# A change to a kernel

A Trainium2 kernel in raw Bass. Each change is traced through the code before it is run; then its result is given, and at the end why.

## The inputs

From the reference program:

~~~python
D_MODEL = 1024
BATCH = 1
SEQ = 256
DEPTH = 2
GRID_W = 64
CTX_LEN = 256
HEAD_DIM = 64
ROPE_THETA = 10000.0
Q_BLOCK = 128
EPS = 1e-6
B_WIDTH = D_MODEL // 4
B_GROUPS = 4
B_GROUP_DIM = B_WIDTH // B_GROUPS
POOL_WINDOWS = (2, 4, 8, 16)
A_WIDTH = D_MODEL - B_WIDTH
A_Q_HEADS = A_WIDTH // HEAD_DIM
A_KV_HEADS = A_Q_HEADS // 3
A_GROUP = A_Q_HEADS // A_KV_HEADS
A_KV_WIDTH = A_KV_HEADS * HEAD_DIM
A_IN_WIDTH = A_WIDTH + 2 * A_KV_WIDTH + B_WIDTH
D_CH = D_MODEL // 4
C_QK_DIM = HEAD_DIM
C_V_DIM = 2 * HEAD_DIM
C_WIDTH = D_MODEL - D_CH
C_HEADS = C_WIDTH // C_V_DIM
CONV_WIDTH = 31
C_IN_WIDTH = 3 * C_WIDTH + 2 * D_CH
FFN_HIDDEN = -(-8 * D_MODEL // (3 * 256)) * 256
ALPHA = (2.0 * DEPTH) ** 0.25
BETA = (8.0 * DEPTH) ** -0.25
F32 = jnp.float32
N_MEM = 256
N_MIXERS = 2
D_MIX = D_MODEL
ML_HEADS = 4
ML_HEAD_DIM = 192
ML_WIDTH = ML_HEADS * ML_HEAD_DIM
ML_CHUNK = 64
RG_WIDTH = 768
RG_BLOCKS = 8
RG_BLOCK_DIM = RG_WIDTH // RG_BLOCKS
RG_CONV = 4
RG_C = 8.0
def setup_inputs(seed=0):
    out = dict(first_inputs(seed))
    for name, value in second_inputs(seed + 1).items():
        if name != "x":
            out[name + "_2"] = value
    return out
def setup_inputs(seed=0):
    import zlib
    import numpy as np
    out = dict(_drawn_inputs(seed))
    spreads = {}
    factors = {'ab_q_gain': 8.0,
     'ab_k_gain': 8.0,
     'ab_pool_scale': 8.0,
     'cd_lambda_q1': 4.581,
     'cd_lambda_k1': 8.0,
     'cd_lambda_q2': 8.0,
     'cd_lambda_k2': 8.0,
     'cd_subln_gain': 8.0,
     'cd_conv_b': 8.0,
     'cd_conv_ln_g': 8.0,
     'cd_conv_ln_b': 8.0,
     'ada_b': 4.349,
     'mlstm_norm_g_2': 8.0,
     'rglru_conv_b_2': 7.358,
     'rglru_b_a_2': 22.698,
     'rglru_b_x_2': 8.0,
     'ln1_b_2': 3.363,
     'peer_w_q_2': 7.512,
     'peer_subkeys_2': 7.503,
     'peer_u_2': 8.0,
     'peer_v_2': 7.542,
     'ln2_b_2': 3.558}
    for name, (base, spread) in spreads.items():
        noise = np.random.default_rng([zlib.crc32(name.encode()), seed]).standard_normal(out[name].shape)
        drawn = base * np.exp(spread * noise) if base else spread * noise
        out[name] = __import__('jax').numpy.asarray(drawn.astype(out[name].dtype))
    for name, factor in factors.items():
        out[name] = (out[name] * factor).astype(out[name].dtype)
    return out
~~~

## The kernel

This version passes the check below. Parts that the changes do not touch are left out, as marked.

~~~python
import math
from contextlib import ExitStack
import numpy as np
import concourse.bass as bass
from concourse import mybir
ALU = mybir.AluOpType
ACT = mybir.ActivationFunctionType
F32 = mybir.dt.float32
F32R = mybir.dt.float32r
BF16 = mybir.dt.bfloat16
U32 = mybir.dt.uint32
AX_X = mybir.AxisListType.X
P = 128
D = 1024
T = 256
KD = D // P
# ... lines 17 to 44 left out
def const_layout():
    at, off = {}, 0
    for name, n in (("ident", P), ("mean_d", P), ("mean_64", P), ("mean_128", P), ("mean_192", P), ("mean_192_half", 2 * P), ("mean_256", P),
# ... lines 48 to 52 left out
def param_layout():
# ... lines 54 to 58 left out
    for n in range(4):
        names += [(f"ln{n}{k}", KD) for k in ("g1", "b1", "g2", "b2")]
# ... lines 61 to 178 left out
        self.eng, self.sem, self.n = eng, sem, 0
# ... lines 180 to 209 left out
def program(nc, a, out, spread_rows):
    ctx = ExitStack()
    with ctx:
        def sb(name, shape, dt=F32):
            return ctx.enter_context(nc.sbuf_tensor(name, shape, dt))
        def sem(name):
            return ctx.enter_context(nc.semaphore(name))
# ... lines 217 to 228 left out
        cols = sb("cols", [P, 128])
        neg_lam = sb("neg_lam", [P, 1])
        eps_col = sb("eps_col", [P, 2])
        arena = sb("arena", [P, 24064])
# ... lines 233 to 235 left out
        ps = ctx.enter_context(nc.psum_tensor("ps", [P, 8, 512], F32))
        wide = ps[:, 0:4, :].rearrange("p b (c n) -> p (b c) n", c=2)
        pair = ps[:, 4:6, :]
        single = ps[:, 6:8, :]
        def const(name, rows=P, lo_row=0):
            lo, hi = C_AT[name]
            return consts[lo_row:lo_row + rows, lo:hi]
# ... lines 243 to 252 left out
        def over(v, n):
            return v.unsqueeze(1).to_broadcast([v.shape[0], n, v.shape[1]])
        PROJ, MIXED, WORK = 0, 13312, 18432
# ... lines 256 to 258 left out
        work = part(WORK, 5632)
# ... lines 260 to 295 left out
        best_key_f = rest(1024, 2 * PH, 2, TOPK)
        cand = rest(1536, 2, 2, TOPK * TOPK)
        left_keys = rest(2560, 2, TOPK * TOPK)
        top = rest(3072, PH, 2, TOPK)
        top_at = rest(3328, PH, 2, TOPK).bitcast(U32)
        half_at = [rest(3584 + i * 256, PH, 2, TOPK).bitcast(U32) for i in range(2)]
        half_at_f = [rest(4096 + i * 256, PH, 2, TOPK) for i in range(2)]
        picked = rest(4608, 2 * 4, TOPK, TOPK)
        picks = rest(6656, 3, 2, P)
# ... lines 305 to 310 stand in the diff
        def norm_var(h):
            return ps[:, 0 if h >= MH // 2 else 7, (h % 2) * T:(h % 2 + 1) * T]
        stage = {e: sem(f"{n}_stages") for e, n in (("p", "tensor"), ("a", "scalar"), ("v", "vector"), ("g", "gpsimd"))}
        loaded = sem("loaded")
        filled = [sem(f"slot{i}_filled") for i in range(R)]
        block_used = sem("block_used")
        later_kept = sem("later_memory_kept")
        mem_loaded, subk_loaded, rg_loaded = sem("mem_loaded"), sem("subkeys_loaded"), sem("rg_loaded")
        tile_out = [sem("even_tile_out"), sem("odd_tile_out")]
# ... lines 320 to 328 left out
        res_ready, ln_mean, ln_centred, ln_squared, ln_var, ln_scaled, ln_x, x_high = (sem(n) for n in (
            "res_ready", "ln_mean", "ln_centred", "ln_squared", "ln_var", "ln_scaled", "ln_x", "x_high"))
# ... lines 331 to 346 left out
            sem(n) for n in (
                "query_kept", "keys_scored", "best_of_half", "candidates_ready", "places_ready", "picked_products",
                "picks_shifted", "picks_exp", "picks_ready", "picks_turned", "picks_kept"))
        hot_ready = sem("hot_ready")
        hot_j_made = sem("hot_j_made")
        ada_rows, ada_turned = sem("ada_rows"), sem("ada_turned")
        g_ready, g_kept = sem("g_ready"), sem("g_kept")
        g_stored = [sem("g_stored0"), sem("g_stored1")]
        g_read = [sem("g_read0"), sem("g_read1")]
# ... lines 356 to 361 stand in the diff
            if beside(l, n):
                return 5 if (l, n) == (1, 4) else 7
            return 6 if (l, n) == (1, 2) else 2 + n % 2
        def beside(l, n):
            return (0, 4) <= (l, n) <= (1, 1) or (l, n) >= (1, 3)
        def ada_sum(l, n):
            return ps[:, ada_bank(l, n), 0:QUARTER]
        def ada_columns(l, n):
# ... lines 370 to 428 left out
        def _(sp):
# ... lines 430 to 453 left out
            def stream_peer(l):
# ... lines 455 to 458 left out
                def pair(j, b):
# ... lines 460 to 474 left out
                for j in range(PAIRS):
                    place.steps(sp, 1, 2, lambda _, par, b: pair(j, b))
# ... lines 477 to 486 left out
        def _(pool):
            chain = Chain(pool, chain_g)
            g_ = nc.gpsimd
            def pool_windows():
# ... lines 491 to 495 left out
                for s in range(2):
# ... lines 497 to 502 left out
                    inv = const("inv_count").rearrange("p (n t) -> p n t", n=2)
# ... lines 504 to 510 left out
            def causal():
                enter(pool, "mlstm")
                for h in range(MH):
                    for c in range(2):
                        pool.wait_ge(m_weight, 3 * h + c + 1)
                        w = work[:, (2 * (h % 2) + c) * T:(2 * (h % 2) + c + 1) * T]
# ... lines 517 to 519 left out
            def choose(l):
# ... lines 521 to 524 left out
                def sums(h):
# ... lines 526 to 528 left out
                    for t in range(2):
                        last = t_(cand[:, h % 2, t, :].rearrange("p (a b) -> p a b", a=TOPK),
                                  best[:, 2 * h, t, :].unsqueeze(2).to_broadcast(grid),
                                  best[:, 2 * h + 1, t, :].unsqueeze(1).to_broadcast(grid), ALU.add)
# ... lines 533 to 546 left out
            for l in (2, 3):
                if l == 3:
                    enter(pool, "project3")
                    pool.dma_start(work[0:RB, 2560:2560 + 2 * NRB * RB], a["rg_w"]).then_inc(rg_loaded, 16)
# ... lines 551 to 562 left out
        def _(pe):
            place = RingPlace()
            n_out = [0, 0]
            n_unit, n_ln, n_hid, n_mean, n_back, n_split, n_tile = [0], [0], [0], [0], [0], [0], [0]
            mm = nc.tensor.matmul
# ... lines 568 to 572 left out
            def ada_block(l, n, k, blk):
                if k == 0:
                    pe.wait_ge(ada_out, 6 * l + n - (0 if (0, 4) <= (l, n) <= (1, 1) else 1))
                for q in range(4):
                    last = mm(ada_sum(l, n)[32 * q:32 * (q + 1), :], cond_wide[:, k, :],
                              ring[:, blk[0], q * QUARTER:(q + 1) * QUARTER], start=(k == 0), stop=(k == KD - 1))
                last.then_inc(block_used, 1)
            def ada_turn(l, n):
                pe.wait_ge(ada_rows, 6 * l + n + 1)
                for c in range(2):
                    at = (n % 2) * QUARTER + c * P
                    last = mm(ada_columns(l, n)[:, 8 * c:8 * (c + 1)], ada_row[:, at:at + P], const("pick"),
                              start=True, stop=True)
                last.then_inc(ada_turned, 1)
            def ada(l):
# ... lines 588 to 590 left out
                def turn(n):
# ... lines 592 to 594 left out
                    for c in range(2):
                        at = (n % 2) * QUARTER + c * P
                        last = mm(pair[:, n % 2, 8 * c:8 * (c + 1)], ada_row[:, at:at + P], const("pick"),
                                  start=True, stop=True)
                    last.then_inc(ada_turned, 1)
                def one(n, par, b):
                    for k in range(KD):
                        wait_filled(b[k])
                        for q in range(4):
                            last = mm(ps[32 * q:32 * (q + 1), par, 0:QUARTER], cond_wide[:, k, :],
# ... lines 605 to 611 left out
            def x_ready(k):
                pe.wait_ge(ln_x, KD * (n_ln[0] - 1) + k + 1)
            def project(src, runs, fresh=False):
                for run, (_, n, t0, nt, form, width) in enumerate(runs):
                    def one(m, par, b):
# ... lines 617 to 623 left out
                        if form == FEATURES:
                            for k in range(KD):
                                if fresh and run == 0 and isinstance(m, int) and m == 0:
                                    x_ready(k)
                                last = mm(pair[0:width, par, 0:nt], w[:, k, :], src[:, k, t0:t0 + nt],
                                          start=(k == 0), stop=(k == KD - 1))
                        else:
                            for t in range(nt // P):
                                for k in range(KD):
                                    last = mm(pair[:, par, t * P:(t + 1) * P],
# ... lines 634 to 639 left out
            def means(name, ones, n, tiles):
                enter(pe, name)
                for i in range(tiles):
# ... lines 643 to 645 left out
                    mm(pair[:, i % 2, 0:n], const(ones), work[:, (i % 2) * 512:(i % 2) * 512 + n],
# ... lines 647 to 649 left out
            def project_early(l):
# ... lines 651 to 654 left out
                def product(n, b):
# ... lines 656 to 660 left out
                    for t in range(1 if form == FEATURES else nt // P):
                        for k in range(KD):
                            if l == 1 and n == 0:
                                pe.wait_ge(mod_ready, k + 1)
                            if form == FEATURES:
                                last = mm(pair[:, n % 2, 0:nt], w[:, k, :], hT[:, k, t0:t0 + nt],
                                          start=(k == 0), stop=(k == KD - 1))
                            else:
                                last = mm(pair[:, n % 2, t * P:(t + 1) * P],
# ... lines 670 to 672 left out
                def mean(i):
# ... lines 674 to 676 left out
                    mm(single[:, i % 2, :], const("mean_64"), work[:, (i % 2) * 512:(i % 2 + 1) * 512],
                       start=True, stop=True).then_inc(mean_ready, 1)
                def partner(i):
# ... lines 680 to 686 left out
                    mm(ps[:, i % 2, 0:T], const("rot"), proj[:, j, lat:lat + T],
                       start=True, stop=True).then_inc(turned_pos, 1)
                def conv_mean(i):
                    pe.wait_ge(conv_v if i == 0 else conv_a, 1 if i == 0 else 2)
                    for k in range(2):
                        last = mm(ps[:, 2 + i, 0:T], const("mean_256"), (squares if i else conved)[:, k, :],
# ... lines 693 to 713 left out
            def attend(l):
# ... lines 715 to 717 left out
                def scores(i):
# ... lines 719 to 721 left out
                    for r in range(2):
                        last = mm(scores_at(i, u["nk"])[:, r, :], u["q"][r], u["k"][r], start=True, stop=True)
                    last.then_inc(s_ready, 1)
                def turn(i):
# ... lines 726 to 731 left out
                    for half in range(1 if u["diff"] else 2):
                        for c in range(u["nk"] // P):
                            last = nc.tensor.transpose(pair[:, half, c * P:(c + 1) * P],
                                                       probs[:, i % 2, half, c * P:(c + 1) * P], const("ident"))
                    last.then_inc(t_ready, 1)
                def heads(i):
# ... lines 738 to 744 left out
                    for c in range(chunks):
                        for half in range(1 if u["diff"] else 2):
                            rows = slice(0, P) if u["diff"] else HALVES[half]
                            last = mm(ps[rows, 6, (i % 2) * P:(i % 2 + 1) * P], u["v"](c, half),
# ... lines 749 to 751 left out
                def norm_sums(v):
                    for h in range(MH):
                        dst = norm_var(h) if v else norm_means[:, h, :]
                        for i, (_, t) in enumerate(m_tiles(h, 0)):
                            src = norm_squares[:, t, :] if v else mixed[:, t, 0:T]
                            ones = const("mean_192_half")[:, (h % 2) * P:(h % 2 + 1) * P] if i else const("mean_192")
                            last = mm(dst, ones, src, start=(i == 0), stop=(i == 1))
                    last.then_inc(mn_p, 1)
                def later_memory(m, b):
# ... lines 761 to 766 left out
                    for c in range(1 if m < 2 else 2):
                        for k in range(KD):
                            if m < 2:
                                last = mm(ps[:, bank, 0:T], w[:, k, :], res[:, k, :], start=(k == 0), stop=(k == KD - 1))
                            else:
                                last = mm(ps[:, bank, c * P:(c + 1) * P], res[:, k, c * P:(c + 1) * P], w[:, k, :],
# ... lines 773 to 820 left out
            def accumulate(i, rhs, blk, rows, final):
                for m in range(KD):
                    if i == 0:
                        last = mm(wide[:, m, :], ring[0:rows, blk[0], m * P:(m + 1) * P], rhs,
                                  start=(m % 2 == 0), stop=False, skip_group_check=True)
                    else:
                        for p, (wp, rp) in enumerate(((0, 0), (0, 1), (1, 0))):
                            last = mm(wide[:, m, :], w_split[0:rows, blk[3], wp, m * P:(m + 1) * P],
# ... lines 829 to 833 left out
            def passes(dst, w, at, rhs, first, final, shared=False):
                for i, (wp, rp) in enumerate(((0, 0), (0, 1), (1, 0))):
                    last = mm(dst, w_split[:, w, wp, at:at + P], rhs[rp], start=(first and i == 0),
# ... lines 837 to 854 left out
                if hi == len(tiles):
                    n_tile[0] += len(tiles) - 1
                    norm(name)
            def norm(name, between=None):
                for k in range(KD):
                    pe.wait_ge(res_ready, KD * n_ln[0] + k + 1)
                    last = mm(pair[:, 0, 0:T], const("mean_d"), res[:, k, :], start=(k == 0), stop=(k == KD - 1))
                last.then_inc(ln_mean, 1)
                if between:
# ... lines 864 to 872 stand in the diff
                    for c in range(2):
                        for i, (hp, wp) in enumerate(((0, 0), (0, 1), (1, 0))):
                            last = mm(ps[:, 2 * r + c, :], h_split[:, ph, hp, r * P:(r + 1) * P],
                                      w_split[:, b[3], wp, c * 512:(c + 1) * 512],
                                      start=(first and i == 0), stop=(final and i == 2),
                                      skip_group_check=True)
                        if final and (r, c) != (1, 1):
                            last.then_inc(bank_ready, 1)
# ... lines 881 to 923 left out
            def turn_back(by_token):
                pe.wait_ge(rows_kept, 4 * (n_back[0] + 1))
                for m in range(KD):
                    for r in range(2):
                        last = nc.tensor.transpose(wide[:, m, r * P:(r + 1) * P], by_token[:, r, m * P:(m + 1) * P],
                                                   const("ident"))
# ... lines 930 to 932 left out
            def pool_mix():
                enter(pe, "pool")
                for s in range(2):
                    for n in range(2):
                        at = 10 * (T + 32) + (2 * s + n) * T
                        last = mm(ps[:, 4 + 2 * s + n, 0:T], param("pool_w", n * P, n=P), windows[:, at:at + T],
# ... lines 939 to 941 left out
            def gates():
                for g in range(2):
                    for k in range(KD):
                        if g == 0:
                            x_ready(k)
                        last = mm(ps[0:MH, g, 0:T], gate_w[:, k, g * MH:(g + 1) * MH], x[:, LAT, k, :],
                                  start=(k == 0), stop=(k == KD - 1))
                last.then_inc(gates_p, 1)
            def gate_columns():
                pe.wait_ge(gates_v, 2)
                for c in range(2):
                    last = mm(single[:, 0, c * MH:(c + 1) * MH], work[0:MH, 2048 + c * P:2048 + (c + 1) * P],
                              const("ident", MH)[:, 0:MH], start=True, stop=True)
                last.then_inc(gates_p, 1)
            def mlstm():
                enter(pe, "mlstm")
                def spread_rows(h):
                    if h >= 2:
                        pe.wait_ge(m_weight, 3 * (h - 1))
                    for i, at in enumerate((2304, 2560)):
                        last = mm(pair[:, h % 2, i * T:(i + 1) * T], const("head_rows", MH)[:, h * P:(h + 1) * P],
                                  work[0:MH, at:at + T], start=True, stop=True)
                    last.then_inc(m_cast, 1)
                def score(h):
                    if h >= 2:
                        pe.wait_ge(m_st, h - 1)
                    for c in range(2):
                        for i, ((rows, kt), (_, qt)) in enumerate(zip(m_tiles(h, 6), m_tiles(h, 0))):
                            last = mm(wide[:, 4 * (h % 2) + c, :], proj[rows, kt, c * P:(c + 1) * P],
                                      proj[rows, qt, 0:T], start=(i == 0), stop=(i == 1))
                    last.then_inc(m_score, 1)
                def sums(h):
# ... lines 974 to 977 left out
                    w = [work[:, (2 * (h % 2) + c) * T:(2 * (h % 2) + c + 1) * T] for c in range(2)]
                    for c in range(2):
                        mm(wide[:, 4 * (h % 2) + 2, :], proj[:, ta, c * P:(c + 1) * P], w[c],
                           start=(c == 0), stop=(c == 1))
                    for c in range(2):
                        mm(single[half, h % 2, 0:T], proj[:, tb, c * P + half.start:c * P + half.stop], w[c],
                           start=(c == 0), stop=(c == 1))
                    for c in range(2):
                        last = mm(wide[:, 4 * (h % 2) + 3, :], const("ones"), w[c], start=(c == 0), stop=(c == 1))
# ... lines 987 to 994 left out
            def rglru_gates(first):
                w = work[0:RB, 2560:2560 + 2 * NRB * RB].rearrange("p (g c) -> p g c", c=RB)
# ... lines 997 to 1001 left out
                for g in range(12) if first else range(12, 2 * NRB):
                    last = mm(rg_sum(g), w[:, g, :], proj[0:RB, g % NRB, T:2 * T], start=True, stop=True)
                last.then_inc(rg_p, 1)
            def peer(l):
# ... lines 1006 to 1009 left out
                def query(m, b):
# ... lines 1011 to 1013 left out
                    for k in range(KD):
                        last = mm(single[:, m % 2, 0:T], ring[:, b[0], k * P:(k + 1) * P], x[:, LAT, k, :],
                                  start=(k == 0), stop=(k == KD - 1))
                    last.then_inc(block_used, 1)
                def score(m):
# ... lines 1019 to 1021 left out
                    for t in range(2):
                        last = mm(ps[:, m % 4, t * P:(t + 1) * P], four[:, m % 4, t * P:(t + 1) * P], subk[:, m % 2, :],
# ... lines 1024 to 1033 left out
                def plain_in(u, blk):
# ... lines 1035 to 1037 left out
                    for k in range(KD):
                        last = mm(ps[:, 4 + u % 2, 0:T], ring[:, blk[0], k * P:(k + 1) * P], x[:, LAT, k, :],
# ... lines 1040 to 1050 left out
                def spread(s):
                    pe.wait_ge(hot_ready, U_SPREAD * lb + s + 1)
                    for half in range(2):
# ... lines 1054 to 1056 left out
                        for u in range(4):
                            for c in range(3):
                                last = mm(ps[:, bank, u * KEYS:(u + 1) * KEYS], hot_w[:, s % 2, c, :, 4 * half + u],
                                          hot_i[:, s % 2, 4 * half + u, :], start=(c == 0), stop=(c == 2))
                        last.then_inc(g_ready, 1)
                def turn_picks():
                    pe.wait_ge(k_pick, l - 1)
                    for t in range(2):
                        for i in range(3):
                            last = mm(single[:, t, i * P:(i + 1) * P], picks[:, i, t, :], const("ident"),
# ... lines 1067 to 1070 left out
                def first_query_and_input(b):
                    wait_filled(b[0])
                    wait_filled(b[1])
                    for k in range(KD):
                        x_ready(k)
                        query_last = mm(single[:, 0, 0:T], ring[:, b[0][0], k * P:(k + 1) * P], x[:, LAT, k, :],
# ... lines 1077 to 1079 left out
                        input_last = mm(ps[:, 4, 0:T], ring[:, b[1][0], k * P:(k + 1) * P], x[:, LAT, k, :],
# ... lines 1081 to 1161 left out
        def _(act):
            place = RingPlace()
            n_unit, n_ln, n_hid, n_sq, n_back, n_later = [0], [0], [0], [0], [0], [0]
# ... lines 1165 to 1167 left out
            def project(name, runs, at, done):
                done += first_block(name)
                for first, n, _, nt, _, width in runs:
                    def one(i):
                        for par in range(2):
# ... lines 1173 to 1176 left out
                            f(dst, pair[0:width, par, 0:nt], ACT.Copy).then_inc(tile_out[par], 1)
# ... lines 1178 to 1187 left out
            def project_rglru():
# ... lines 1189 to 1194 left out
                def decays(lo, hi):
                    for g in range(lo, hi):
                        f(a_[:, g, :], r[:, g, :], ACT.Exp,
                          scale=cols[0:RB, 24 + g:25 + g])
                        last = f(th[:, g, :], r[:, g, :], ACT.Tanh,
                                 scale=cols[0:RB, 32 + g:33 + g])
# ... lines 1201 to 1203 left out
                f(cols[0:RB, 16:24], cols[0:RB, 8:16], ACT.Exp, scale=-1.0).then_inc(rg_a, 1)
# ... lines 1205 to 1221 left out
                for half in range(2):
                    act.wait_ge(rg_v, 3 + half)
                    f(r[:, 4 * half:4 * half + 4, :], r[:, 4 * half:4 * half + 4, :], ACT.Sqrt).then_inc(rooted, 1)
            def project_early(l):
                enter(act, f"project{l}")
                for n, (j, _, nt, _) in enumerate(project_tiles(l)):
                    act.wait_ge(block_used, product_block(l, n) + 1)
                    f(proj[:, j, 0:nt], pair[:, n % 2, 0:nt], ACT.Copy).then_inc(early_out, 1)
                    if l == 0 and n < len(ROPE[0]):
# ... lines 1231 to 1233 left out
                        f(work[:, (n % 2) * 512:(n % 2 + 1) * 512], proj[:, j, :], ACT.Square).then_inc(squared, 1)
                    if l == 0 and 0 <= n - 1 < len(ROPE[0]):
# ... lines 1236 to 1239 left out
                        root(work[:, 1024 + b * 512:1024 + (b + 1) * 512], single[:, b, :], 0)
# ... lines 1241 to 1246 left out
                    if l == 1 and n == len(project_tiles(1)) - 3:
                        act.wait_ge(conv_p, 2)
                        root(work[:, 1024:1024 + T], ps[:, 3, 0:T], 0)
# ... lines 1250 to 1261 left out
            def root(dst, src, eps):
                f(dst, src, ACT.Sqrt, bias=eps_col[0:dst.shape[0], eps:eps + 1]).then_inc(rooted, 1)
            def heads_squares(name, tiles):
                enter(act, name)
                for i in range(len(tiles) + 1):
                    if i < len(tiles):
# ... lines 1268 to 1270 left out
                        f(work[:, (i % 2) * 512:(i % 2) * 512 + n], tiles[i], ACT.Square).then_inc(squared, 1)
                    if i:
# ... lines 1273 to 1276 left out
                        root(work[:, 1024 + b * 512:1024 + b * 512 + n], pair[:, b, 0:n], 0)
                n_sq[0] += len(tiles)
                leave()
            def attend(l):
# ... lines 1281 to 1287 left out
                def exps(i):
# ... lines 1289 to 1292 left out
                    for r in range(2):
                        last = f(probs[:, i % 2, r, 0:units[i]["nk"]], scores_at(i, units[i]["nk"])[:, r, :], ACT.Exp,
                                 bias=cols[:, 8 + b + r:9 + b + r], scale=HD ** -0.5,
                                 accum_out=cols[:, 16 + b + r:17 + b + r])
                    last.then_inc(e_ready, 1)
                def turned(i):
# ... lines 1299 to 1303 left out
                    f(probsT[:, i % 2, half * 512:half * 512 + u["nk"]], pair[:, half, 0:u["nk"]], ACT.Copy)\
# ... lines 1305 to 1312 left out
                if l == 2:
# ... lines 1314 to 1323 left out
                    root(norm_root[:, 0:2, :], ps[:, 7, :].rearrange("p (h t) -> p h t", h=2), 1)
                    root(norm_root[:, 2:4, :], ps[:, 0, :].rearrange("p (h t) -> p h t", h=2), 1)
# ... lines 1326 to 1354 left out
            def shifted(s, ln, k12, k):
                f(x[:, s, k, :], res[:, k, :], ACT.Identity, bias=param(f"ln{ln}b{k12}", k)).then_inc(ln_x, 1)
            def norm(name, s, ln, k12, follow=None, prepare=None, between=None):
                if prepare:
                    prepare()
                for q in range(4):
                    act.wait_ge(ln_centred, 4 * n_ln[0] + q + 1)
                    f(work[:, q * 2 * T:(q + 1) * 2 * T].rearrange("p (k t) -> p k t", k=2), res[:, 2 * q:2 * q + 2, :],
                      ACT.Square).then_inc(ln_squared, 1)
# ... lines 1364 to 1370 stand in the diff
                        shifted(s, ln, k12, k)
                    if follow == "shift":
                        f(x_split[:, 0, k, :], h2[:, k, :], ACT.Identity, bias=cols[:, 104 + k:105 + k]).then_inc(x_high, 1)
                    elif follow == "split":
                        f(x_split[:, 0, k, :], res[:, k, :], ACT.Identity, bias=param(f"ln{ln}b{k12}", k)).then_inc(x_high, 1)
                n_ln[0] += 1
            def high_of(b, lag, rows=P):
                slot, turn, seq, w = b
                act.wait_ge(filled[slot], (turn + 1) * 16)
# ... lines 1380 to 1494 left out
            f(cols[:, 34:36], cols[:, 32:34], ACT.Exp).then_inc(lam_exp, 1)
            leave()
            for l in range(2):
# ... lines 1498 to 1510 left out
                for n in ((CTX, LAT) if l == 0 else (LAT,)):
# ... lines 1512 to 1514 left out
                    norm(f"out{l}{n}", n, l, 1, "shift", lambda: first_highs(f"hidden{l}{n}"))
                    hidden(f"hidden{l}{n}", FH, 2, n, l)
            for l in (2, 3):
                enter(act, f"project{l}")
                if l == 2:
                    act.wait_ge(gates_v, 1)
                    f(work[0:MH, 768:1024], work[0:MH, 512:768], ACT.Exp, scale=-1.0).then_inc(gates_a, 1)
# ... lines 1522 to 1530 left out
                if l == 2:
                    enter(act, "mlstm")
                    for h in range(MH):
# ... lines 1534 to 1537 left out
                        for c in range(2):
                            at = (2 * (h % 2) + c) * T
                            f(work[:, at:at + T], pair[:, h % 2, 0:T], ACT.Exp, scale=-1.0,
                              bias=cols[:, c * MH + h:c * MH + h + 1]).then_inc(m_weight, 1)
                        f(work[:, 1024 + (h % 2) * T:1024 + (h % 2 + 1) * T], pair[:, h % 2, T:2 * T],
# ... lines 1543 to 1550 left out
        def _(dve):
            chain = Chain(dve, chain_v)
            place = RingPlace()
            n_unit, n_ln, n_follow, n_hid, n_sq, n_root, n_back, n_tile = [0], [0], [0], [0], [0], [0], [0], [0]
# ... lines 1555 to 1557 left out
            def inverse_root(t):
                n_root[0] += 1
                dve.wait_ge(rooted, n_root[0])
                chain(v.reciprocal(t, t))
            def heads_norm(name, tiles, gain, factor):
                enter(dve, name)
                chain(v.tensor_scalar(cols[:, 40:41], gain, factor, None, ALU.mult))
                for i, t in enumerate(tiles):
                    n = t.shape[1]
                    r = work[:, 1024 + (i % 2) * 512:1024 + (i % 2) * 512 + n]
                    inverse_root(r)
                    v.scalar_tensor_tensor(t, t, cols[:, 40:41], r, ALU.mult, ALU.mult).then_inc(normed, 1)
                n_sq[0] += len(tiles)
                leave()
            def rotate(l, i):
# ... lines 1573 to 1575 left out
                s = work[:, 2048 + (i % 2) * T:2048 + (i % 2 + 1) * T]
                dve.wait_ge(turned_pos, base + i + 1)
                v.tensor_tensor(s, ps[:, i % 2, 0:T], const("sin"), ALU.mult)
                chain(v.tensor_tensor(t, t, const("cos"), ALU.mult))
                v.tensor_tensor(t, t, s, ALU.add).then_inc(roped, 1)
            def project_early(l):
                enter(dve, f"project{l}")
                for i in range(len(ROPE[l])):
                    if l == 0:
                        t = proj[:, i, :]
                        r = work[:, 1024 + (i % 2) * 512:1024 + (i % 2 + 1) * 512]
                        inverse_root(r)
# ... lines 1588 to 1599 left out
                else:
# ... lines 1601 to 1603 left out
                    inverse_root(work[:, 1024:1024 + T])
                    v.tensor_tensor(conved, conved, over(work[:, 1024:1024 + T], 2), ALU.mult)
# ... lines 1606 to 1624 left out
            def attend(l):
# ... lines 1626 to 1628 left out
                def maxima(i):
                    b = 4 * (i % 2)
                    dve.wait_ge(s_ready, base + i + 1)
                    chain(v.tensor_reduce(cols[:, b:b + 2], scores_at(i, units[i]["nk"]), AX_X, ALU.max))
                    v.tensor_scalar(cols[:, 8 + b:10 + b], cols[:, b:b + 2], -HD ** -0.5, None,
                                    ALU.mult).then_inc(m_ready, 1)
                def divided(i):
                    b = 4 * (i % 2)
                    dve.wait_ge(e_ready, base + i + 1)
                    chain(v.reciprocal(cols[:, 24 + b:26 + b], cols[:, 16 + b:18 + b]))
                    one, two = (probs[:, i % 2, half, 0:units[i]["nk"]] for half in range(2))
                    if units[i]["diff"]:
                        v.tensor_scalar(cols[:, 26 + b:27 + b], cols[:, 25 + b:26 + b], neg_lam[:, 0:1], None, ALU.mult)
                        chain(v.tensor_scalar(one, one, cols[:, 24 + b:25 + b], None, ALU.mult))
                        last = v.scalar_tensor_tensor(one, two, cols[:, 26 + b:27 + b], one, ALU.mult, ALU.add)
                    else:
                        v.tensor_scalar(one, one, cols[:, 24 + b:25 + b], None, ALU.mult)
                        last = v.tensor_scalar(two, two, cols[:, 25 + b:26 + b], None, ALU.mult)
                    last.then_inc(d_ready, 1)
                def turned(i):
# ... lines 1649 to 1652 left out
                    v.tensor_copy(probsT[:, i % 2, 0:u["nk"]], pair[:, 0, 0:u["nk"]]).then_inc(pt_first, 1)
# ... lines 1654 to 1660 left out
                def scaled(h):
                    dve.wait_ge(rooted, n_root[0] + 1 + h // 2)
                    if h == 0:
                        dve.wait_ge(mn_v, 1)
                    chain(v.reciprocal(norm_root[:, h, :], norm_root[:, h, :]))
# ... lines 1666 to 1669 left out
                if l == 2:
# ... lines 1671 to 1687 left out
                    n_root[0] += 2
# ... lines 1689 to 1711 left out
            def biased(l, n):
                dve.wait_ge(ada_turned, 6 * l + n + 1)
                src = pair[:, n % 2, 0:2 * KD] if (l, n // 2) == (0, 0) else ada_columns(l, n)
                for c in range(2):
                    last = v.tensor_tensor(mod[:, l, n * KD + c:(n + 1) * KD:2, :],
                                           src[:, 8 * c:8 * (c + 1)].rearrange("p (q j) -> p q j", j=2),
                                           param(f"ada_b{l}", n * KD, n=KD)[:, c:KD:2].unsqueeze(2)
                                           .to_broadcast([P, 4, 2]), ALU.add)
# ... lines 1720 to 1724 left out
            def gated_sum(name, s, l, part_):
                j = 1 if s == CTX else 0
                if name.startswith("hidden") or name == f"out0{LAT}":
                    dve.wait_ge(ln_x, KD * n_ln[0])
# ... lines 1729 to 1733 left out
            def complete(name, k):
# ... lines 1735 to 1737 left out
                elif k < KD - 2:
                    dve.wait_ge(sum_ready, 3 * (n_ln[0] - n_back[0]) + k // 2 + 1)
# ... lines 1740 to 1746 left out
            def norm(name, s, ln, k12, follow=None, prepare=None):
                gain, shift = param(f"ln{ln}g{k12}", n=KD), param(f"ln{ln}b{k12}", n=KD)
                dve.wait_ge(ln_mean, n_ln[0] + 1)
                for q in range(4):
                    two = res[:, 2 * q:2 * q + 2, :]
                    v.tensor_tensor(two, two, over(pair[:, 0, 0:T], 2), ALU.subtract).then_inc(ln_centred, 1)
                if prepare:
                    prepare()
                if follow == "shift":
                    j = 1 if s == CTX else 0
                    scale2, shift2 = mod[:, ln, 4 * KD:5 * KD, j], mod[:, ln, 3 * KD:4 * KD, j]
                    v.tensor_tensor(cols[:, 96:96 + KD], gain, scale2, ALU.mult)
# ... lines 1759 to 1766 stand in the diff
                    v.scalar_tensor_tensor(x_split[:, 1, k, :], scaled[:, k, :], shift[:, k:k + 1],
# ... lines 1768 to 1774 stand in the diff
                    low(KD - 1)
                    n_follow[0] += 1
                n_ln[0] += 1
            def out_lows(name, tiles, lo=1, hi=None):
                place.at = first_block(name) + lo
                base = split_before(name)
                for i in range(lo, hi or len(tiles)):
                    tile, rows = tiles[i]
                    place.steps(dve, 1, 1, lambda _, par, b: low_of(b[0], base + i, rows))
                    dve.wait_ge(tile_high, n_tile[0] + i)
# ... lines 1785 to 1804 left out
            def hidden(name, n, unit, l):
# ... lines 1806 to 1808 left out
                def later(lo, hi):
                    for k in range(lo, hi):
                        v.scalar_tensor_tensor(res[:, k, :], res[:, k, :], param(f"ln{l}g1", k),
                                               work[:, 4096:4096 + T], ALU.mult, ALU.mult).then_inc(ln_later, 1)
# ... lines 1813 to 1834 left out
            def log1p(dst, e, s, s2):
                chain(v.tensor_scalar(s, e, 2.0, None, ALU.add))
                chain(v.reciprocal(s, s))
# ... lines 1838 to 1844 left out
            def gates():
                enter(dve, "project2")
                def row(i):
                    return work[0:MH, i * T:(i + 1) * T]
# ... lines 1849 to 1866 left out
                v.tensor_copy(cols[:, 0:2 * MH], single[:, 0, 0:2 * MH])
                leave()
            def mlstm():
                enter(dve, "mlstm")
                def weighted(h):
                    dve.wait_ge(m_score, h + 1)
                    dve.wait_ge(m_mask, 2 * h + 2)
                    for c in range(2):
                        w = work[:, (2 * (h % 2) + c) * T:(2 * (h % 2) + c + 1) * T]
# ... lines 1876 to 1878 left out
                def divided(h):
                    dve.wait_ge(m_sum, h + 1)
                    dve.wait_ge(m_weight, 3 * h + 3)
                    floor = work[:, 1024 + (h % 2) * T:1024 + (h % 2 + 1) * T]
# ... lines 1883 to 1885 left out
                    chain(v.reciprocal(floor, floor))
# ... lines 1887 to 1896 left out
            def rglru():
                enter(dve, "project3")
                W = T + RG_CONV - 1
                xp = work[0:RB, 0:NRB * W].rearrange("p (g t) -> p g t", g=NRB)
                xc, r, i_, a_, th = rg_tiles()
                chain(v.tensor_scalar(cols[0:RB, 8:16], param("r_lam", 0, RB, NRB), -1.0, None, ALU.mult))
                chain(v.tensor_tensor(cols[0:RB, 8:16], cols[0:RB, 8:16], param("r_lam", 0, RB, NRB), ALU.max))
# ... lines 1904 to 1925 left out
                log1p(cols[0:RB, 48:56], cols[0:RB, 16:24], cols[0:RB, 56:64], cols[0:RB, 64:72])
                chain(v.tensor_scalar(cols[0:RB, 72:80], param("r_lam", 0, RB, NRB), -1.0, 0.0, ALU.mult, ALU.max))
                chain(v.tensor_tensor(cols[0:RB, 48:56], cols[0:RB, 48:56], cols[0:RB, 72:80], ALU.add))
                v.tensor_scalar(cols[0:RB, 24:32], cols[0:RB, 48:56], -RG_C, None, ALU.mult)
                v.tensor_scalar(cols[0:RB, 32:40], cols[0:RB, 48:56], RG_C, None, ALU.mult).then_inc(rg_v, 1)
                dve.wait_ge(rg_a, 2)
                chain(v.tensor_tensor(i_, i_, xc, ALU.mult))
                for half in range(2):
# ... lines 1934 to 1936 left out
                    chain(v.reciprocal(rh, rh))
                    chain(v.scalar_tensor_tensor(rh, th_h, 2.0, rh, ALU.mult, ALU.mult))
                    v.tensor_scalar(rh, rh, ROOT_MIN, None, ALU.max).then_inc(rg_v, 1)
            def rglru_scans(i):
                xc, r, i_, a_, th = rg_tiles()
                if i % 2 == 0:
                    n_root[0] += 1
                    dve.wait_ge(rooted, n_root[0])
# ... lines 1945 to 1952 left out
            def peer(l):
# ... lines 1954 to 1989 left out
                def finals(h):
# ... lines 1991 to 1995 left out
                    for i in range(2):
                        at = half_at_f[i][:, h].rearrange("p t k -> p (t k)")
                        last = v.tensor_tensor(picked[:, 4 * (h % 2) + 2 * i:4 * (h % 2) + 2 * i + 2].rearrange("p t k n -> p (t k) n"),
                                               at.unsqueeze(2).to_broadcast([P, 2 * TOPK, TOPK]),
                                               over(const("iota")[:, 0:TOPK], 2 * TOPK), ALU.is_equal)
# ... lines 2001 to 2016 left out
                v.tensor_tensor(by_head, top, top[:, :, :, 0:1].to_broadcast([P, PH, 2, TOPK]), ALU.subtract)\
# ... lines 2018 to 2022 left out
                chain(v.reciprocal(top_sum, top_sum))
                v.tensor_tensor(picks[:, 2].rearrange("p t (h k) -> p t h k", h=PH), w,
                                top_sum.unsqueeze(3).to_broadcast([P, 2, PH, TOPK]), ALU.mult)
                key_of(PH - 1).then_inc(k_pick, 1)
                v.tensor_copy(key_row, const("iota"))
                v.tensor_copy(places, const("iota").unsqueeze(2).to_broadcast([P, KEYS, GROUP]))
                dve.wait_ge(k_keep, 2 * (l - 1))
                tables()
                def hot(s):
# ... lines 2032 to 2036 left out
                    v.tensor_tensor(hot_i[:, b], over(key_row, GROUP),
                                    keys[:, 0, at].unsqueeze(2).to_broadcast([P, GROUP, KEYS]), ALU.is_equal)
                    dve.wait_ge(hot_j_made, n + 1)
                    v.tensor_tensor(hot_w[:, b], hot_j[:, b].unsqueeze(1).to_broadcast([P, 3, KEYS, GROUP]),
                                    weight3[:, :, at].unsqueeze(2).to_broadcast([P, 3, KEYS, GROUP]), ALU.mult)\
# ... lines 2042 to 2090 left out
            for i in range(2):
                v.tensor_tensor(work[:, i * HD:(i + 1) * HD], param(f"lq{i + 1}", n=HD), param(f"lk{i + 1}", n=HD),
# ... lines 2093 to 2095 left out
            v.tensor_reduce(cols[:, 32:34], work[:, 0:2 * HD].rearrange("p (a b) -> p a b", a=2), AX_X, ALU.add)\
                .then_inc(lam_sum, 1)
            dve.wait_ge(lam_exp, 1)
            chain(v.tensor_tensor(neg_lam[:, :], cols[:, 35:36], cols[:, 34:35], ALU.subtract))
# ... lines 2100 to 2107 left out
            def modulate(l):
                for k in range(KD):
                    if l:
                        dve.wait_ge(ln_x, KD * (n_ln[0] - 1) + k + 1)
# ... lines 2112 to 2304 left out
~~~

## The check

Each version is built for the chip and then run in the instruction-level simulator with its race detector on. The run must end, and the outputs must be finite and agree with the reference within bounds. A version can fail by a data race, a semaphore race, a deadlock, NaN or inf, wrong values, a read of memory that it has not written, or a refusal by the build. The simulator fills memory that was never written with NaN and refuses most reads of bytes that still belong to an earlier tile. The race detector takes semaphore waits and drains, with what follows from them, as order. Queue order serves between TensorE's matmuls and transposes, except in the row-tile case below; on another engine it does not order a compute instruction's write after an earlier compute instruction's read, whatever the distance. It also counts as data races, when nothing orders them, two engines on one PSUM bank and 32-partition quadrant, reads included; two matmuls from different row tiles of one tiling mode into one bank and quadrant; and two Pool instructions in which different Q7 cores both read or both write the same 16 partitions, the cores being counted from each operand's start partition. A wait on an engine's compute instruction covers its earlier compute instructions. Most reads of SBUF or PSUM bytes last written under another tensor's name are refused, padding included.

## Change 1, to the kernel above

~~~diff
--- before.py
+++ after.py
@@ -305,6 +305,7 @@
         top_w = rest(7424, 2, P)
         top_sum = rest(7680, 2, PH)
         rest_sums = rest(7696, 2, TOPK * TOPK)
+        ln_columns = cols[:, 124:126]
         norm_squares = part(WORK + 4096, 6, T)
         norm_root = part(PROJ, MH, T)
         norm_means = ps[:, 6:8, :].rearrange("p b (c n) -> p (b c) n", c=2)
@@ -356,6 +357,7 @@
         coef_made, coef_high, coef_ready, gelu_made = (sem(n) for n in (
             "coef_made", "coef_high", "coef_ready", "gelu_made"))
         rooted = sem("rooted")
+        ln_inverse, ln_rows = sem("ln_inverse"), sem("ln_rows")
         stored = sem("stored")
         bank_ready, rows_kept, back_ready = sem("bank_ready"), sem("rows_kept"), sem("back_ready")
         def ada_bank(l, n):
@@ -864,9 +866,15 @@
                     between()
                 for k in range(KD):
                     pe.wait_ge(ln_squared, 4 * n_ln[0] + k // 2 + 1)
-                    last = mm(pair[:, 1, 0:T], const("mean_d"), work[:, k * T:(k + 1) * T],
-                              start=(k == 0), stop=(k == KD - 1))
+                    for h in range(2):
+                        last = mm(ps[:, 5 + 2 * h, 0:1], work[:, k * T + h * P:k * T + (h + 1) * P], const("mean_d")[:, 0:1],
+                                  start=(k == 0), stop=(k == KD - 1))
                 last.then_inc(ln_var, 1)
+                pe.wait_ge(ln_inverse, n_ln[0] + 1)
+                for h in range(2):
+                    last = mm(pair[:, 1, h * P:(h + 1) * P], ln_columns[:, h:h + 1].to_broadcast([P, P]), const("ident"),
+                              start=True, stop=True)
+                last.then_inc(ln_rows, 1)
                 n_ln[0] += 1
             def token_rows(ph, b, first, final):
                 for r in range(2):
@@ -1364,7 +1372,7 @@
                 if between:
                     between()
                 act.wait_ge(ln_var, n_ln[0] + 1)
-                root(work[:, 4096:4096 + T], pair[:, 1, 0:T], 0 if ln < 2 else 1)
+                root(ln_columns, ps[:, 5:8:2, 0], 0 if ln < 2 else 1)
                 for k in range(KD):
                     act.wait_ge(ln_scaled, KD * n_ln[0] + k + 1)
                     if follow != "shift":
@@ -1759,8 +1767,11 @@
                     chain(v.tensor_tensor(cols[:, 104:104 + KD], shift, scale2, ALU.mult))
                     chain(v.tensor_tensor(cols[:, 104:104 + KD], cols[:, 104:104 + KD], shift2, ALU.add))
                     gain, shift = cols[:, 96:96 + KD], cols[:, 104:104 + KD]
-                inverse_root(work[:, 4096:4096 + T])
+                n_root[0] += 1
+                dve.wait_ge(rooted, n_root[0])
+                v.reciprocal(ln_columns, ln_columns).then_inc(ln_inverse, 1)
                 dve.wait_ge(ln_centred, 4 * (n_ln[0] + 1))
+                dve.wait_ge(ln_rows, n_ln[0] + 1)
                 scaled = h2 if follow == "shift" else res
                 def low(k):
                     dve.wait_ge(x_high, KD * n_follow[0] + k + 1)
@@ -1768,7 +1779,7 @@
                                            x_split[:, 0, k, :].bitcast(F32), ALU.add, ALU.subtract).then_inc(x_low, 1)
                 for k in range(KD):
                     v.scalar_tensor_tensor(scaled[:, k, :], res[:, k, :], gain[:, k:k + 1],
-                                           work[:, 4096:4096 + T], ALU.mult, ALU.mult).then_inc(ln_scaled, 1)
+                                           pair[:, 1, 0:T], ALU.mult, ALU.mult).then_inc(ln_scaled, 1)
                     if follow and k:
                         low(k - 1)
                 if follow:
~~~

### Trace

1. The hunks in order.
 - `ln_columns = cols[:, 124:126]`: a new view of `cols`, which is [128, 128] F32.
 - Two new semaphores, `ln_inverse` and `ln_rows`.
 - PE `norm`: the variance goes to column 0 of banks 5 and 7. After `ln_inverse` the inverse roots are spread over `pair[:, 1, 0:T]`, bank 5, and `ln_rows` is raised.
 - ACT `norm`: `root` writes `ln_columns` from `ps[:, 5:8:2, 0]`. It used to write `work[:, 4096:4096 + T]`.
 - DVE `norm`: a reciprocal on `ln_columns` replaces `inverse_root(work[:, 4096:4096 + T])`, and a wait on `ln_rows` is added.
 - DVE `norm`: the last factor of the scaling is `pair[:, 1, 0:T]` instead of `work[:, 4096:4096 + T]`.

2. Shapes of the variance matmuls. The stationary operand is `work[:, k * T + h * P:k * T + (h + 1) * P]`, [128 features, 128 tokens]. The moving operand is one column of `mean_d`, [128, 1]. The output is [128 tokens, 1]. For k=0, h=0 the columns are 0:128; for k=3, h=1 they are 896:1024; for k=7, h=1 they are 1920:2048. All lie inside the eight squares that ACT writes at 0:2048. Each h has its own bank, 5 or 7, so `start=(k == 0)` of one cannot clear the other's bits. Each group ends with k=7. The sum is the variance per token, as before but by partition.

3. ACT operand. `ps[:, 5:8:2, 0]` picks banks 5 and 7, column 0, giving [128, 2], which matches `ln_columns`. The later dimension steps along the same partition, 1024 fp32, so partitions still come from dim 0. `eps_col[0:128, eps:eps + 1]` is a legal bias. `last.then_inc(ln_var, 1)` sits on the last matmul (k=7, h=1), and matmuls complete in program order, so both banks are ready at the wait. This closes.

4. The spread. `ln_columns[:, h:h + 1].to_broadcast([P, P])` is stationary and `ident` is moving: out[i, j] = sum over p of column[p] * ident[p, j] = column[j]. Every partition receives the row of 128 inverse roots, and h=1 fills 128:256. Both groups in bank 5 are single matmuls, so the second `start=True` destroys no open sum.

5. Could the spread overwrite the variance before ACT reads it? PE waits for `ln_inverse`, DVE increments it after waiting `rooted`, and `rooted` is incremented by the ACT root that read banks 5 and 7. The order holds. In the first norm the values are `ln_var` 1, then the next `rooted`, then `ln_inverse` 1, then `ln_rows` 1; the next norm needs 2 of each. `n_root[0] += 1` keeps the count that `inverse_root` kept. No cycle appears: DVE's wait on `ln_rows` follows its own increment of `ln_inverse`, and ACT's `ln_scaled` wait follows its root.

6. Reuse of `ln_columns`. The next root waits for `ln_var` n+1, issued by PE after the earlier spread matmuls, so those reads are complete. The printed uses of `cols` reach 111 (`104 + k`), so 124:126 meets none of them; left-out uses cannot be checked.

7. DVE now reads bank 5 through all eight scalings. Might PE write bank 5 while k=7 is still being read? ACT's `shifted` for k follows `ln_scaled` k+1, and `x_ready(7)` therefore follows the last bank-5 read. In `project` with `fresh`, tile 0 uses bank 4 and waits all eight; tile 1, bank 5, comes later. `first_query_and_input` writes banks 6 and 4 and also waits all k. For follow "shift", `low(KD - 1)` comes after the last scaling; the PE lines of the hidden unit that wait on it are left out. The scaling has one PSUM tensor input, `pair[:, 1, 0:T]`, so the limit of one PSUM tensor input per VectorE instruction stated by the Trainium skill's PSUM page is kept.

8. Bank 7 is also `ada_bank` for blocks where `beside` holds, for example (0, 4). Is an `ada_block` sum open there across a norm? A start would clear its bits. The interleaving lines are left out, so this stays undecided.

9. The removed write. Before the change, ACT root and DVE reciprocal left the inverse root in `work[:, 4096:4096 + T]`. Which other printed lines read it? In DVE `hidden`:
 `v.scalar_tensor_tensor(res[:, k, :], res[:, k, :], param(f"ln{l}g1", k), work[:, 4096:4096 + T], ALU.mult, ALU.mult).then_inc(ln_later, 1)`
 This `later` is not in the diff. It exists because under follow "shift" the norm writes `h2` and leaves `res` only centred; `scaled = h2 if follow == "shift" else res`. The residual then still needs gain times inverse root, and `later` supplies it from `work`.

10. Does the norm before `hidden` use "shift"? ACT calls `norm(f"out{l}{n}", n, l, 1, "shift", ...)` and then `hidden(f"hidden{l}{n}", FH, 2, n, l)`, with l=0 and n in (CTX, LAT) first. So at hidden0 CTX, `later` for k=0, a middle k=4 and k=7 multiplies `res` by bytes that no norm writes any more. No hunk adds a copy from `pair[:, 1]` or `ln_columns` into `work[:, 4096:4352]`. The fault is met on every schedule.

11. What do those bytes hold at the first `later`? The region is arena columns 22528:22784. Printed layer-0 users of `work`: squares 0:1024, roots 1024:2048, rotation scratch 2048:2560, norm squares 0:2048, all below 4096. `norm_squares` at `WORK + 4096` is written only for l=2, after hidden0. The mLSTM scratch also comes later. `windows` reaches 3904 from its own base, which is left out along with the bases of probs and probsT. So no printed line writes 4096:4352 before hidden0 CTX. On that evidence the bytes are unwritten and NaN-filled; an unprinted writer would make them finite garbage instead.

12. Consequence. NaN in the factor makes all of `res` NaN. It is then the residual added to the feed-forward result, and the next layer norm spreads it over features by the mean matmul. If some left-out line had written these bytes, the residual would be scaled by unrelated numbers and the values would be wrong. The arena is a single tensor, so no refusal over another tensor's name follows.

13. Weighing. The certain fault is `later`'s read of `work[:, 4096:4096 + T]`, which has lost its producer. Bank 7 beside the ada blocks is only possible. The forecast is NaN reaching the residual in the first feed-forward, with finite wrong values as the near alternative.

Verdict before the run: it produces NaN or inf (chance of passing: 3 in 100).

### Result

The version read memory that it had not written, or went out of bounds.

~~~text
RuntimeError: Attempt to read data for sbuf tensor arena (id: 19) accessed memory that's uninitialized
~~~

## Trying a fix

Steps 9 to 11 found it: the `arena` bytes of the message are most likely `work[:, 4096:4096 + T]`, read by `later` without a producer. The message gives no column. "shift" norms must fill them again; copying the spread row there also lets their scalings release bank 5.

~~~diff
--- before.py
+++ after.py
@@ -1773,4 +1773,8 @@
                 dve.wait_ge(ln_centred, 4 * (n_ln[0] + 1))
                 dve.wait_ge(ln_rows, n_ln[0] + 1)
+                factor = pair[:, 1, 0:T]
+                if follow == "shift":
+                    factor = work[:, 4096:4096 + T]
+                    chain(v.tensor_copy(factor, pair[:, 1, 0:T]))
                 scaled = h2 if follow == "shift" else res
                 def low(k):
@@ -1780,5 +1784,5 @@
                 for k in range(KD):
                     v.scalar_tensor_tensor(scaled[:, k, :], res[:, k, :], gain[:, k:k + 1],
-                                           pair[:, 1, 0:T], ALU.mult, ALU.mult).then_inc(ln_scaled, 1)
+                                           factor, ALU.mult, ALU.mult).then_inc(ln_scaled, 1)
                     if follow and k:
                         low(k - 1)
~~~

The chained copy fills the row before any scaling or `later` reads it, and the chained shift sums before it order it after earlier DVE reads. It adds no count to the norm's semaphores and no space. The main risk is one the first stop may have hidden: bank 7 now takes a variance column, and an ada sum may be open or unread there. The lines that would decide this are left out, so passing is likely but not certain. Chance of passing: 72 in 100.

The patched version passed the check.

The run confirms that refilling the row before `later` ends the refusal; it was not run on a chip. The patch cures the fault. "must fill them again" is too strong: another SBUF row would do if `later` read it. It gives up a part of the change, since "shift" scalings read `work` again and wait for the copy.

## Why change 1 failed

The deciding rule, that a version can fail by a read of memory that it has not written, comes from the check. Before the change, `root(work[:, 4096:4096 + T], ...)` and `inverse_root(work[:, 4096:4096 + T])` protected the read in `later`. The patched version adds a write to these columns and passes, which bears out that they were the unwritten ones.

A chip would be harmed too (not run): by the code, `later` would multiply the residual by leftover SBUF contents instead of the inverse root.

The trace in hindsight. The cause was reached. Step 9 decided it, by finding `later` still reading the removed destination; step 10 showed the unit follows a "shift" norm. Step 13's "NaN reaching the residual" is false in form: the simulator refused the read of uninitialized bytes, so nothing was multiplied, and the verdict's class, NaN or inf, was wrong. Step 12's spread through the mean matmul was likewise never reached. The column range 22528:22784 in step 11 recounts correctly, but the step rested on unprinted bases and lines. Step 8 is too broad in one point: `beside(1, 4)` holds, yet `ada_bank(1, 4)` is bank 5. Its doubt over bank 7 is left open by the failing run. The patched version keeps the variance column in that bank and passes, so the simulator raised nothing there; nothing was run on a chip.

To carry over. When a normalisation factor moves to a new buffer, search every later reader of the old one, above all a deferred scaling of a residual that the norm left only centred.
